# A change to a kernel

A Trainium2 kernel in raw Bass. Each change is traced through the code before it is run; then its result is given, and at the end why.

## The inputs

From the reference program:

~~~python
D_MODEL = 1024
BATCH = 1
SEQ = 256
DEPTH = 2
DEC_BATCH = 8
DEC_SEQ = 8
PAST_LEN = 1024
PAGE_SIZE = 128
N_EVEN = (DEPTH + 1) // 2
N_ODD = DEPTH // 2
H_A = 8
DK_A = 32
DV_A = 64
QK_A = H_A * 2 * DK_A
W_A = H_A * DV_A
A_COLS = 2 * QK_A + W_A
H_B = 8
N_B = 64
W_B = H_B * N_B
LORA_W = 64
LORA_A = 64
LORA_G = 128
B_COLS = 3 * W_B + LORA_W + LORA_A + LORA_G
IN_COLS_EVEN = A_COLS + B_COLS
MIX_EVEN = W_A + W_B
CHUNK = 128
G_C = 8
E_C = 2 * D_MODEL
CG = E_C // G_C
D_FF = 2816
N_EXPERTS = 8
TOP_K = 2
D_FF_E = 1408
Q_BLOCK = 128
RMS_EPS = 1e-6
LN_EPS = 1e-5
LNX_EPS = 64e-5
NEG_INF = -1e30
kernel_name = 'hybrid_diffattn_rwkv7_gmlp_moe_step'
~~~

The reference program's inputs, by name, type and shape:

~~~text
x_prompt: float32 [1, 256, 1024]
x_sample: float32 [8, 8, 1024]
cache_k: float32 [1, 80, 128, 8, 64]
cache_v: float32 [1, 80, 128, 8, 64]
state_wkv: float32 [1, 8, 8, 64, 64]
state_shift: float32 [1, 8, 1792]
page_table: int32 [8, 8]
c_prompt: float32 [1, 1024]
c_sample: float32 [8, 1024]
w_mod: float32 [2, 1024, 6144]
b_mod: float32 [2, 6144]
norm1_g: float32 [2, 1024]
norm2_g: float32 [2, 1024]
final_g: float32 [1024]
w_in_e: float32 [1, 1024, 3328]
w_out_e: float32 [1, 1024, 1024]
lam_q1: float32 [1, 32]
lam_k1: float32 [1, 32]
lam_q2: float32 [1, 32]
lam_k2: float32 [1, 32]
subln_g: float32 [1, 64]
mu_b: float32 [1, 1792]
w0: float32 [1, 512]
w_up: float32 [1, 64, 512]
a0: float32 [1, 512]
a_up: float32 [1, 64, 512]
g_up: float32 [1, 128, 512]
k_k: float32 [1, 512]
k_a: float32 [1, 512]
r_k: float32 [1, 8, 64]
lnx_g: float32 [1, 512]
lnx_b: float32 [1, 512]
w_in_o: float32 [1, 1024, 4096]
lnv_g: float32 [1, 2048]
lnv_b: float32 [1, 2048]
w_s: float32 [1, 8, 128, 128]
b_s: float32 [1, 8, 128]
w_out_o: float32 [1, 2048, 1024]
ffn_gate: float32 [1, 1024, 2816]
ffn_up: float32 [1, 1024, 2816]
ffn_down: float32 [1, 2816, 1024]
router_w: float32 [1, 1024, 8]
router_b: float32 [1, 8]
exp_gate: float32 [1, 8, 1024, 1408]
exp_up: float32 [1, 8, 1024, 1408]
exp_down: float32 [1, 8, 1408, 1024]
~~~

## The kernel

This version passes the check below. Parts that the changes do not touch are left out, as marked.

~~~python
import math
from contextlib import ExitStack
import concourse.bass as bass
import numpy as np
from concourse import mybir
F32 = mybir.dt.float32
F32R = mybir.dt.float32r
I32 = mybir.dt.int32
ALU = mybir.AluOpType
ACT = mybir.ActivationFunctionType
AX = mybir.AxisListType
ds = bass.ds
P = 128
D = 1024
KT = D // P
TP, NB, DS = 256, 8, 8
# ... lines 17 to 24 left out
EC, GC, CHUNK = 2048, 8, 128
DFF, DFE, NE = 2816, 1408, 8
FT, FE = DFF // P, DFE // P
RING = 4
SLOT = 22 * P
CAP = 128
# ... lines 31 to 39 left out
N_IN_O, N_OUT_O, N_EXP = 16, 8, FE + 4
# ... lines 41 to 47 left out
G_OUT_O = G_IN_O + N_IN_O
G_EXP = G_OUT_O + N_OUT_O
DONE0 = RING
READ0 = 2
S_IN_E = 0
S_GU = S_IN_E + N_IN_E
# ... lines 54 to 59 stand in the diff
    def at(self, name, turn=0):
        return turn * len(self.names) + (self.base + self.names.index(name) + 1)
def by_four(eng, n, body):
    full = n // RING
    if full > 1:
        with eng.Fori(0, full) as i:
            for k in range(RING):
                body(i * RING + k, k, i)
    elif full:
        for k in range(RING):
            body(k, k, 0)
    for k in range(n % RING):
        body(full * RING + k, k, full)
# ... lines 73 to 121 left out
def program(nc, ctx, a, o):
    def sb(name, shape, dt=F32):
        return ctx.enter_context(nc.sbuf_tensor(name, shape, dt))
    def sem(name):
        return ctx.enter_context(nc.semaphore(name))
    ring = sb("ring", [P, RING, SLOT])
# ... lines 128 to 135 left out
    cst, at = {}, 0
# ... lines 137 to 154 left out
    def split_tensor(name, at, *shape):
        assert at + int(np.prod(shape)) <= n_arena
        with ExitStack() as place:
            if at:
                place.enter_context(nc.sbuf_tensor(f"below_{name}", [P, at], F32))
            return place.enter_context(nc.sbuf_tensor(name, [P, *shape], F32R))
    hid_hi, hid_lo = (split_tensor(n, x * FT * T, FT, T) for x, n in enumerate(("hid_hi", "hid_lo")))
# ... lines 162 to 170 left out
    um_hi, um_lo = (split_tensor(n, at_um + x * (EC // P) * T, EC // P, T)
                    for x, n in enumerate(("um_hi", "um_lo")))
    ps = ctx.enter_context(nc.psum_tensor("ps", [P, 8, 512], F32))
    class Area:
        def __init__(self, at=0):
            self.at = at
        def take(self, *shape):
            n = int(np.prod(shape))
            v = arena[:, self.at:self.at + n]
            self.at += n
            assert self.at <= n_arena, (self.at, n_arena)
            if len(shape) == 2:
                v = v.rearrange("p (a b) -> p a b", b=shape[1])
            elif len(shape) == 3:
                v = v.rearrange("p (a b c) -> p a b c", b=shape[1], c=shape[2])
            return v
    ident, block64 = cst["ident"], cst["block64"]
# ... lines 188 to 190 left out
    landed = [sem(f"weights_landed{s}") for s in range(RING)]
    chunk_done, chunk_read = sem("chunk_done"), sem("chunk_read")
# ... lines 193 to 198 left out
    def wait_weights(eng, g0, k, i):
        eng.wait_ge(landed[slot(g0, k)], 16 * (use(g0, k, i) + 1))
    def wait_psum(eng, g0, c):
        eng.wait_ge(chunk_read, c + (g0 + 1))
    def wait_done(eng, g0, c):
        eng.wait_ge(chunk_done, c + (g0 + 1 + DONE0))
# ... lines 205 to 208 left out
    hi_ready, lo_ready = sem("weights_hi"), sem("weights_lo")
    def parts(s0, k, kt, n, stride=SLOT):
        at = ((s0 + k) % 2) * stride
        return [wsplit[:, x + at:x + at + kt * n].rearrange("p (k n) -> p k n", n=n)
                for x in (0, 2 * stride)]
    def split_hi(eng, copy, g0, s0, c, k, i, kt, n, stride=SLOT):
        wait_weights(eng, g0, k, i)
        eng.wait_ge(chunk_done, c + (g0 - 1 + DONE0))
        copy(parts(s0, k, kt, n, stride)[0], slot_view(g0, k, kt, n)).then_inc(hi_ready, 1)
    def split_lo(eng, g0, s0, c, k, i, kt, n, stride=SLOT):
        eng.wait_ge(hi_ready, c + (s0 + 1))
        hi, lo = parts(s0, k, kt, n, stride)
        eng.tensor_tensor(lo, slot_view(g0, k, kt, n), hi.bitcast(F32), ALU.subtract
                          ).then_inc(lo_ready, 1)
    def split_both(dve, g0, s0, n_chunks, kt, n, stride=SLOT):
        def body(c, k, i):
            split_hi(dve, nc.vector.tensor_copy, g0, s0, c, k, i, kt, n, stride)
            split_lo(dve, g0, s0, c, k, i, kt, n, stride)
        by_four(dve, n_chunks, body)
    def act_copy(out, in_):
        return nc.scalar.activation(out, in_, ACT.Copy)
    def split_hi_all(act, g0, s0, n_chunks, kt, n, stride=SLOT):
        by_four(act, n_chunks, lambda c, k, i: split_hi(act, act_copy, g0, s0, c, k, i, kt, n, stride))
    def split_lo_all(pool, g0, s0, n_chunks, kt, n, stride=SLOT):
        by_four(pool, n_chunks, lambda c, k, i: split_lo(pool, g0, s0, c, k, i, kt, n, stride))
    def three_passes(out, w, x, first, last):
        for p, (u, v) in enumerate(((w[0], x[0]), (w[0], x[1]), (w[1], x[0]))):
            mm = nc.tensor.matmul(out, u, v, start=first and p == 0, stop=last and p == 2)
        return mm
    silu_ready, modrow_ready, mod_turned, mod_ready = (
        sem("silu_ready"), sem("modrow_ready"), sem("mod_turned"), sem("mod_ready"))
    def mod_tensor(pe, g0, u, unit):
        pe.wait_ge(silu_ready, 1)
        pe.wait_ge(mod_ready, unit + 1)
        for k in range(4):
            wait_weights(pe, g0, k, u)
            if k == 0:
                pe.wait_ge(chunk_read, RING * u + (g0 + READ0))
# ... lines 247 to 252 left out
            mm.then_inc(chunk_done, 1)
# ... lines 254 to 257 left out
    def mod_scalar(act, g0, u, unit):
        act.wait_ge(chunk_done, RING * u + (g0 + RING + DONE0))
        act.wait_ge(mod_ready, unit + 1)
        nc.scalar.activation(modrow[:, :], ps[:, 5, 0:2 * P], ACT.Copy).then_inc(chunk_read, 4)
# ... lines 262 to 287 left out
        for kt in range(KT):
# ... lines 289 to 291 left out
    def norm_vector(dve, n, layer, sc, sh, mod_count):
# ... lines 293 to 311 left out
        else:
# ... lines 313 to 320 left out
            last = nc.vector.tensor_tensor(
                hs, hs, modT[:, layer, sh:sh + KT, 1:NC_].unsqueeze(3).to_broadcast(full), ALU.add)
        if n < 3:
# ... lines 324 to 326 left out
            last = nc.vector.tensor_tensor(hx_lo[:, :, :], hT[:, :, :], hx_hi[:, :, :].bitcast(F32),
# ... lines 328 to 344 left out
    def columns_tensor(pe, g0, n, kt, tiles, rhs, first_wait):
        first_wait(pe)
        def body(c, k, i):
            wait_weights(pe, g0, k, i)
            wait_psum(pe, g0, c)
            w = slot_view(g0, k, kt, tiles * P)
            for t in range(tiles):
                for q in range(kt):
                    mm = nc.tensor.matmul(ps[:, pbank(g0, k) + t, 0:T], w[:, q, t * P:t * P + P],
                                          rhs[:, q, :], start=q == 0, stop=q == kt - 1)
            mm.then_inc(chunk_done, 1)
        by_four(pe, n, body)
    def columns_split(pe, g0, s0, n, kt, tiles, x, first_wait, stride=SLOT):
        first_wait(pe)
        def body(c, k, i):
            pe.wait_ge(lo_ready, c + (s0 + 1))
            wait_psum(pe, g0, c)
            w = parts(s0, k, kt, tiles * P, stride)
            for t in range(tiles):
                for q in range(kt):
                    mm = three_passes(ps[:, pbank(g0, k) + t, 0:T],
                                      [v[:, q, t * P:t * P + P] for v in w],
                                      [v[:, q, :] for v in x], q == 0, q == kt - 1)
            mm.then_inc(chunk_done, 1)
        by_four(pe, n, body)
    def residual_vector(dve, g0, n, tiles, layer, gate):
        def body(c, k, i):
            dve.drain()
            wait_done(dve, g0, c)
            for t in range(tiles):
                if t:
                    dve.drain()
                residual_tile(dve, ps[:, pbank(g0, k) + t:pbank(g0, k) + t + 1, :], layer, gate,
                              c * tiles + t, chunk_read if t == tiles - 1 else None)
# ... lines 379 to 386 left out
    def in_e_scalar(act):
        def body(c, k, i):
            wait_done(act, G_IN_E, c)
            nc.scalar.activation(projT[:, ds(2 * c, 2), :],
                                 ps[:, pbank(G_IN_E, k):pbank(G_IN_E, k) + 2, 0:T],
                                 ACT.Copy).then_inc(chunk_read, 1)
# ... lines 393 to 400 left out
    for _ in range(2):
# ... lines 402 to 428 left out
    pa_pe = Steps(sem("pattn_pe"), ["prT0", "prT1", "o0", "o1"], 4)
    pa_dve = Steps(sem("pattn_dve"), ["pr0", "pr1", "values"])
    pa_max, pa_exp = sem("pattn_max"), sem("pattn_exp")
    pa_act = Steps(sem("pattn_act"), ["prTs0", "prTs1", "os0", "os1"], 4)
# ... lines 433 to 455 left out
    def vtok_scalar(act):
        act.wait_ge(vtok_pe, 1)
        nc.scalar.activation(Vtok[:, :, :], ps[:, 0:2, :], ACT.Copy).then_inc(vtok_act, 1)
# ... lines 459 to 504 left out
    def pattn_vector(dve, j, more):
# ... lines 506 to 508 left out
        for b in range(2):
# ... lines 510 to 519 left out
            for h2 in range(2):
                last = nc.vector.scalar_tensor_tensor(
# ... lines 522 to 525 left out
        nc.vector.tensor_copy(Vst[:, :, :], Vtok[:, :, ds(j * P, P)]).then_inc(pa_dve.sem, 1)
# ... lines 527 to 536 left out
    def pattn_scalar(act, j, more):
        for b in range(2):
            act.wait_ge(pa_pe.sem, pa_pe.at(f"prT{b}", j))
            nc.scalar.activation(prPT[b][:, :, :].rearrange("p a k -> p (a k)"),
                                 ps[:, 4 + 3 * b, :], ACT.Copy).then_inc(pa_act.sem, 1)
        for b in range(2):
            act.wait_ge(pa_pe.sem, pa_pe.at(f"o{b}", j))
            nc.scalar.activation(mixT[:, ds(j, 1), b * P:b * P + P],
                                 ps[:, 4 + 3 * b:5 + 3 * b, 0:P], ACT.Copy).then_inc(pa_act.sem, 1)
# ... lines 546 to 550 left out
    sa_dve = [Steps(sem(f"sattn_dve{i}"), ["smax", "cm", "om"]) for i in range(2)]
    sa_pe = [Steps(sem(f"sattn_pe{i}"), ["S", "PT", "O", "F"], 4) for i in range(2)]
    sa_act = [Steps(sem(f"sattn_act{i}"), ["vn", "exp", "pT", "ms"], 4) for i in range(2)]
    def sattn_pages(eng, par, i):
        for g in range(NPG):
            page = eng.value_load(ptab[0:1, ds(i * (2 * NPG) + (par * NPG + g), 1)],
                                  min_val=0, max_val=N_POOL - 1)
            if g == 0:
                eng.wait_ge(sa_pe[par].sem, sa_pe[par].at("S", i) - 4)
# ... lines 560 to 562 left out
        for g in range(NPG):
            page = eng.value_load(ptab[0:1, ds(i * (2 * NPG) + (par * NPG + g), 1)],
                                  min_val=0, max_val=N_POOL - 1)
            if g == 0:
                eng.wait_ge(sa_pe[par].sem, sa_pe[par].at("O", i) - 4)
            eng.dma_start(Vp[par][:, g, :], a["cache_v"][ds(page, 1)].rearrange("o p n -> p (o n)")
                          ).then_inc(v_landed[par], 16)
    def sattn_first_load(sp):
        sp.wait_ge(consts_in, 16 * N_CONST_LOADS)
        sp.wait_ge(shift_done, 1)
        sattn_pages(sp, 0, 0)
    def sattn_load(sp):
        sp.wait_ge(pa_pe.sem, pa_pe.at("o1", 3))
# ... lines 576 to 581 left out
        dve.wait_ge(sa_pe[par].sem, sa_pe[par].at("S", i) - 4)
# ... lines 583 to 588 left out
        dve.wait_ge(sa_pe[par].sem, sa_pe[par].at("S", i))
# ... lines 590 to 663 left out
        act.wait_ge(sa_pe[par].sem, sa_pe[par].at("S", i))
# ... lines 665 to 670 left out
    def sattn_scalar(act, i, more):
        for par in range(2):
# ... lines 673 to 677 left out
            nc.scalar.activation(prTs[par][:, :, :].rearrange("p g n -> p (g n)"),
                                 ps[:, 2 * par, :], ACT.Copy).then_inc(sa_act[par].sem, 1)
# ... lines 680 to 682 left out
            nc.scalar.activation(
                mixT[:, 0:4, ds(i * (2 * DS) + (TP + par * DS), DS)],
                ps[:, 2 * par + 1, 64:64 + 4 * DS].rearrange("p (j s) -> p j s", s=DS),
                ACT.Copy).then_inc(sa_act[par].sem, 1)
    sub = {n: sem(f"subnorm_{n}") for n in ("sq", "sum", "var", "root", "scale", "cast", "done")}
# ... lines 688 to 740 left out
    kv_stored, ones_ready = sem("outputs_stored"), sem("ones_ready")
# ... lines 742 to 748 left out
    def shift_vector(dve):
# ... lines 750 to 756 left out
        for m in range(14):
            last = nc.vector.scalar_tensor_tensor(pb[:, m, :], diff[:, m, :], mu[:, m:m + 1],
# ... lines 759 to 764 left out
    def rwkv_loads(pool):
        pool.wait_ge(sa_pe[0].sem, sa_pe[0].at("O", NB // 2 - 1))
        pool.wait_ge(kv_stored, 32)
        for dst, src in ((waup, a["wa_up"]), (gup, a["g_up"]), (scan_keep, a["scan_keep"]),
                         (S9[:, 1:9, :], a["s_init"])):
            pool.dma_start(dst, src).then_inc(rwkv_in, 16)
# ... lines 771 to 774 left out
    def rwkv_prep_scalar(act):
# ... lines 776 to 778 left out
        act.wait_ge(kv_stored, 32)
# ... lines 780 to 816 left out
    def rwkv_prep_vector(dve):
# ... lines 818 to 853 left out
        nc.vector.tensor_tensor(mixT[:, 0:4, :], mixT[:, 0:4, :], ps[:, 0:4, 0:T], ALU.mult
                                ).then_inc(sub["done"], 1)
# ... lines 856 to 887 left out
    def rtile_vector(dve, part, i):
# ... lines 889 to 918 left out
        for s, src in (("s3", 2), ("s4", 3), ("s5", 1))[:3 - part]:
# ... lines 920 to 939 left out
        def chunk_matrices(cc):
# ... lines 941 to 944 left out
            for q in (0, 64):
                last = nc.vector.tensor_tensor(
# ... lines 947 to 983 left out
        for dst, src, s in ((ex1, cum, -KAPPA), (ex2, cum, KAPPA), (ex3, cumprev, -KAPPA)):
# ... lines 985 to 1017 left out
    def rtile_tensor(pe, part, i):
# ... lines 1019 to 1021 left out
        pe.wait_ge(sub["done"], 1)
        for b, src in ((0, stQ), (1, stK), (2, stB), (3, stV)):
# ... lines 1024 to 1131 left out
        pe.wait_ge(r_dve, D_.at("rw", i))
# ... lines 1133 to 1140 left out
    def rwkv_post_scalar(act):
# ... lines 1142 to 1144 left out
        nc.scalar.activation(gg[:, :, :], ps[:, 0:4, 0:T], ACT.Copy).then_inc(po["g_read"], 1)
# ... lines 1146 to 1227 left out
    def gu_tensor(pe):
        pe.wait_ge(h_ready, 2)
        def body(c, k, i):
            pe.wait_ge(lo_ready, c + (S_GU + 1))
            wait_psum(pe, G_GU, c)
            w = parts(S_GU, k, 2 * KT, P)
            for t in range(2):
                for q in range(KT):
                    mm = three_passes(ps[:, pbank(G_GU, k) + t, 0:T],
                                      [v[:, t * KT + q, :] for v in w],
                                      [hx_hi[:, q, :], hx_lo[:, q, :]], q == 0, q == KT - 1)
            mm.then_inc(chunk_done, 1)
        by_four(pe, N_GU, body)
    def gu_split_first(act):
        act.wait_ge(mix_ready, 1)
        act.wait_ge(kv_stored, 16 * 3)
        split_hi(act, act_copy, G_GU, S_GU, 0, 0, 0, 2 * KT, P)
    def gu_scalar(act):
        def body(c, k, i):
            if not (isinstance(c, int) and c == N_GU - 1):
                c1, k1 = c + 1, k + 1
                split_hi(act, act_copy, G_GU, S_GU, c1, k1, i, 2 * KT, P)
            wait_done(act, G_GU, c)
            act.wait_ge(hid_ready, c + 1)
            nc.scalar.activation(sgate[k % 2], ps[:, pbank(G_GU, k), 0:T], ACT.Silu
                                 ).then_inc(hid_act, 1)
        by_four(act, N_GU, body)
    def gu_vector(dve):
        dve.drain().then_inc(hid_ready, 2)
        def body(c, k, i):
            h = htmp[:, k % 2:k % 2 + 1, :]
            hi = hid_hi[:, ds(c, 1), :]
            dve.wait_ge(hid_act, c + 1)
            nc.vector.tensor_tensor(h, sgate[k % 2].unsqueeze(1),
                                    ps[:, pbank(G_GU, k) + 1:pbank(G_GU, k) + 2, 0:T], ALU.mult
                                    ).then_inc(chunk_read, 1)
            dve.drain()
            nc.vector.tensor_copy(hi, h)
            dve.drain()
            nc.vector.tensor_tensor(hid_lo[:, ds(c, 1), :], h, hi.bitcast(F32), ALU.subtract)
            dve.drain().then_inc(hid_ready, 1)
        by_four(dve, N_GU, body)
    aO = Area(0)
    uT = aO.take(EC // P, T)
# ... lines 1272 to 1290 left out
    def odd_loads(pool):
        pool.wait_ge(x_ready, 3)
        for dst, src in ((lnvg, a["lnv_g"].partition_broadcast(P)),
# ... lines 1294 to 1298 left out
            pool.dma_start(dst, src).then_inc(odd_in, 16)
    def in_o_tensor(pe):
        columns_split(pe, G_IN_O, S_IN_O, 8, KT, 2, (hx_hi, hx_lo), lambda e: e.wait_ge(h_ready, 3),
                      KT * 256)
        def body(c, k, i):
            g0, s0 = G_IN_O + 8, S_IN_O + 8
            pe.wait_ge(lo_ready, c + (s0 + 1))
            wait_psum(pe, g0, c)
            w = parts(s0, k, KT, 2 * P, KT * 256)
            for n in range(3):
                rows = P if n < 2 else TS
                for q in range(KT):
                    mm = three_passes(
                        ps[0:rows, pbank(g0, k) + n // 2, (n % 2) * 256:(n % 2) * 256 + 256],
                        [v[:, q, n * P:n * P + rows] for v in (hx_hi, hx_lo)],
                        [v[:, q, :] for v in w], q == 0, q == KT - 1)
            mm.then_inc(chunk_done, 1)
        by_four(pe, 8, body)
    def in_o_scalar(act):
        def body_u(c, k, i):
            wait_done(act, G_IN_O, c)
            b = pbank(G_IN_O, k)
            nc.scalar.activation(uT[:, ds(2 * c, 2), :], ps[:, b:b + 2, 0:T], ACT.Gelu
                                 ).then_inc(chunk_read, 1)
        by_four(act, 8, body_u)
        act.drain().then_inc(u_ready, 1)
        def body_v(c, k, i):
# ... lines 1326 to 1330 left out
            nc.scalar.activation(vtk[0:TS, 2, ds(c * 256, 256)], ps[0:TS, b + 1, 0:256], ACT.Gelu
                                 ).then_inc(chunk_read, 1)
# ... lines 1333 to 1344 left out
    def v_norm_vector(dve):
# ... lines 1346 to 1352 left out
        def statistics(c):
            dve.wait_ge(chunk_read, G_IN_O + 8 + c + 1 + READ0)
# ... lines 1355 to 1378 left out
        for rows, n in parts_:
            last = nc.vector.scalar_tensor_tensor(aggr[rows, n, 2:3], aggr[rows, n, 0:1], -1.0,
                                                  aggr[rows, n, 1:2], ALU.mult, ALU.mult)
        last.then_inc(lnv_scale, 1)
        for half in range(2):
# ... lines 1384 to 1388 left out
            for n in range(2):
                last = nc.vector.tensor_tensor(vtk[:, n, cols], vtk[:, n, cols], lnvb[:, cols],
# ... lines 1391 to 1400 left out
    def mixed_tensor(pe):
        pe.wait_ge(odd_masked, 1)
        for m in range(EC // P):
            g = m // 2
            if m % (EC // P // 2) == 0:
                pe.wait_ge(v_ready, 1 + m // (EC // P // 2))
                pe.wait_ge(v_ready_sample, 1 + m // (EC // P // 2))
# ... lines 1408 to 1414 left out
    def mixed_vector(dve):
        dve.wait_ge(u_ready, 1)
        for m in range(EC // P):
            dve.wait_ge(mixed_mm, m + 1)
            nc.vector.tensor_tensor(mtmp[:, m % 2, :], ps[:, 4 + m % 4, 0:T], bsB[:, m // 2, :],
                                    ALU.add).then_inc(mixed_rd, 1)
# ... lines 1421 to 1449 stand in the diff
    cmpA = aE.take(3, 64)
    cmpB = aE.take(3, 64)
    beaten = aE.take(3, NE)
    sel = aE.take(3, NE + 1)
    gate = aE.take(3, NE + 1)
    rank = aE.take(3, NE + 1)
    tot = aE.take(NE)
    r1 = aE.take(3)
    r2 = aE.take(3)
    rounds_f = aE.take(2)
    router_in = sem("router_loads")
    rt_pe = Steps(sem("router_pe"), ["logits", "lgtok", "h2a", "h2b", "h2c", "rank"])
    rt_act = Steps(sem("router_act"), ["lgT", "h2a", "h2b", "h2c", "exp"])
    rt_dve = Steps(sem("router_dve"), ["max", "gate", "rounds"])
# ... lines 1464 to 1472 stand in the diff
        pool.dma_start(rbB, a["router_b"].partition_broadcast(P)).then_inc(router_in, 16)
    def router_tensor(pe):
        pe.wait_ge(router_in, 32)
        pe.wait_ge(h_ready, 4)
        for q in range(KT):
            mm = nc.tensor.matmul(ps[0:NE, 0, 0:T], rw[:, q, :], hT[:, q, :], start=q == 0,
# ... lines 1479 to 1481 left out
        for n in range(3):
            rows = P if n < 2 else TS
            mm = nc.tensor.transpose(ps[0:rows, 1, n * NE:n * NE + NE], lgT[0:NE, n * P:n * P + rows],
                                     ident[0:NE, 0:NE])
# ... lines 1486 to 1502 left out
    def router_scalar(act):
        act.wait_ge(rt_pe.sem, rt_pe.at("logits"))
        nc.scalar.activation(lgT[0:NE, :], ps[0:NE, 0, 0:T], ACT.Copy).then_inc(rt_act.sem, 1)
# ... lines 1506 to 1513 left out
    def router_vector(dve):
# ... lines 1515 to 1526 left out
        nc.vector.tensor_tensor(ex[:, :, :], lg[:, :, :], r1.unsqueeze(2).to_broadcast([P, 3, NE]),
                                ALU.subtract).then_inc(rt_dve.sem, 1)
# ... lines 1529 to 1571 left out
    def rounds(eng):
        eng.wait_ge(rt_dve.sem, rt_dve.at("rounds"))
        return eng.value_load(rounds_i[0:1, 0:1], min_val=1, max_val=3)
    def each_expert(eng, body, after_round=None):
        n = rounds(eng)
        with eng.Fori(0, n) as r:
            with eng.Fori(0, NE) as e:
                body(e, r * NE + e)
            if after_round is not None:
                after_round()
    S_BASE = [len([g for g in range(G_EXP) if g % RING == s]) for s in range(RING)]
    def expert_slot(j):
        return (G_EXP + j) % RING
    def expert_use(j, turn):
        s = expert_slot(j)
# ... lines 1587 to 1592 stand in the diff
                rows = P if n < 2 else TS
                mm = nc.tensor.matmul(ps[:, 4 + q // 4, (q % 4) * CAP:(q % 4) * CAP + CAP],
                                      h2tok[0:rows, n, q * P:q * P + P], Psel[0:rows, n, :],
                                      start=n == 0, stop=n == 2)
        mm.then_inc(ex_pe.sem, 1)
    def scatter_tensor(pe, hf, done):
        for q in range(4):
            m = 4 * hf + q
# ... lines 1601 to 1623 stand in the diff
                    scatter_tensor(pe, 1, ex_pe.sem)
                if j == 2:
                    pe.wait_ge(ex_dve.sem, ex_dve.at("accB", t))
                    for n in range(3):
                        rows = P if n < 2 else TS
                        mm = nc.tensor.transpose(ps[:, 6, n * P:n * P + rows], Pgat[0:rows, n, :],
                                                 ident[0:rows, 0:rows])
# ... lines 1631 to 1673 stand in the diff
            act.drain().then_inc(ex_act.sem, 1)
        each_expert(act, body)
        act.drain().then_inc(last_ye, 1)
    def select_vector(dve, e):
        for n in range(3):
            nc.vector.tensor_scalar(Psel[:, n, :], cst["iota"], rank[:, n, ds(e, 1)],
                                    sel[:, n, ds(e, 1)], ALU.is_equal, ALU.mult)
        dve.drain()
        for n in range(3):
            last = nc.vector.tensor_scalar(Pgat[:, n, :], Psel[:, n, :], gate[:, n, ds(e, 1)],
# ... lines 1684 to 1688 left out
    def expert_vector(dve):
        nc.vector.memset(ye, 0.0)
        nc.vector.memset(PgT, 0.0)
# ... lines 1692 to 1714 stand in the diff
        accumulate_vector(1)
        dve.drain()
        for m in range(KT):
# ... lines 1718 to 1720 left out
    def load_weights(sp):
        def phase(g0, n, w, c0=0):
            size = w.shape[2]
            def body(c, k, i):
                sp.wait_ge(chunk_done, c + (g0 + 1))
                sp.dma_start(ring[:, slot(g0, k), 0:size],
                             w[ds(c + c0, 1)].rearrange("o p n -> p (o n)")
                             ).then_inc(landed[slot(g0, k)], 16)
            by_four(sp, n, body)
# ... lines 1730 to 1732 left out
        sattn_first_load(sp)
        phase(G_MOD1 + N_MOD_ATTN - 4, 4, a["w_mod"], N_MOD_A + N_MOD_ATTN - 4)
        sattn_load(sp)
        phase(G_MOD1 + N_MOD_ATTN, N_MOD_B - N_MOD_ATTN, a["w_mod"], N_MOD_A + N_MOD_ATTN)
        phase(G_OUT_E, N_OUT_E, a["w_out_e"])
        phase(G_GU, N_GU, a["ffn_gu"])
# ... lines 1739 to 1760 stand in the diff
        (attc, a["attc"]), (lamw[:, :, :].rearrange("p a k -> p (a k)"), a["lamv"].partition_broadcast(P)),
        (ptab[:, :], a["page_table"])]
    N_CONST_LOADS = len(CONST_LOADS) + 1
    block = ctx.enter_context(nc.Block())
    @block.sync
    def _(sp):
        sp.dma_start(cT[:, :, :], a["c_t"]).then_inc(inputs_in, 16)
        sp.dma_start(consts[:, :], a["consts"]).then_inc(inputs_in, 16)
        sp.dma_start(xT[:, :, :], a["x_t"]).then_inc(inputs_in, 16)
        load_weights(sp)
        sp.wait_ge(h_ready, 5)
        sp.dma_start(o["y"], hT[:, :, :]).then_inc(stores, 16)
        sp.wait_ge(stores, 16)
    @block.gpsimd
    def _(pool):
        for dst, src in CONST_LOADS:
            pool.dma_start(dst, src).then_inc(consts_in, 16)
        pool.dma_start(shift_in[:, :, :], a["shift"]).then_inc(consts_in, 16)
        pool.wait_ge(proj_ready, 1)
        pool.dma_start(o["k"], projT[:, 4:8, :]).then_inc(kv_stored, 16)
        pool.dma_start(o["v"], projT[:, 8:12, :]).then_inc(kv_stored, 16)
# ... lines 1782 to 1786 left out
        pool.dma_start(o["wkv"], S9[:, :, :]).then_inc(kv_stored, 16)
        pool.wait_ge(kv_stored, 16 * 3)
        pool.wait_ge(mix_ready, 1)
        split_lo_all(pool, G_GU, S_GU, N_GU, 2 * KT, P)
        split_lo_all(pool, G_DN, S_DN, N_DN, FT, P)
        odd_loads(pool)
        v_norm_sample(pool)
# ... lines 1794 to 1804 stand in the diff
        nc.scalar.activation(cT[:, :, :], cT[:, :, :], ACT.Silu).then_inc(silu_ready, 1)
        norm0 = norm_scalar
        with act.Fori(0, 2) as u:
# ... lines 1808 to 1832 left out
        norm_scalar(act, 2)
        in_o_scalar(act)
        split_hi_all(act, G_OUT_O, S_OUT_O, 2, *out_o_kn)
# ... lines 1836 to 1841 stand in the diff
    @block.vector
    def _(dve):
        nc.vector.memset(ones[:, :], 1.0).then_inc(ones_ready, 1)
        dve.drain().then_inc(mod_ready, 1)
        dve.drain().then_inc(chunk_read, READ0)
# ... lines 1847 to 1876 left out
        residual_vector(dve, G_DN, N_DN, 1, 0, G2)
        norm_vector(dve, 2, 1, SC1, SH1, 12)
        v_norm_vector(dve)
# ... lines 1880 to 1885 stand in the diff
    @block.tensor
    def _(pe):
        pe.drain().then_inc(chunk_done, DONE0)
# ... lines 1889 to 1914 left out
        columns_split(pe, G_DN, S_DN, N_DN, FT, 1, (hid_hi, hid_lo),
                      lambda e: e.wait_ge(hid_ready, N_GU + 2))
        norm_tensor(pe, 2)
# ... lines 1918 to 1924 stand in the diff
        norm_tensor(pe, 4)
def kernel(**inputs):
# ... lines 1927 to 1929 left out
    def tiles(w, cols):
        k, m = w.shape
        return w.reshape(k // P, P, m // cols, cols).transpose(2, 1, 0, 3).reshape(m // cols, P, -1)
    def columns(v):
        return v.reshape(-1, P).T
    x = np.concatenate([n["x_prompt"].reshape(TP, D), n["x_sample"].reshape(TS, D)])
    c = np.concatenate([n["c_prompt"], n["c_sample"], np.zeros((32 - NC_, D), np.float32)])
    k, v = n["cache_k"][0], n["cache_v"][0]
# ... lines 1938 to 1944 stand in the diff
        "consts": np.concatenate(list(const_columns().values()), 1),
        "attc": attention_constants(),
        "scan_keep": scan_mask(),
        "gains": np.stack([columns(g) for g in (n["norm1_g"][0], n["norm2_g"][0], n["norm1_g"][1],
                                                n["norm2_g"][1], n["final_g"])], 1),
        "b_mod": n["b_mod"].reshape(2, 48, P).transpose(2, 0, 1),
        "colsE": np.concatenate(
            [columns(n["mu_b"][0])] + [columns(n[q].reshape(-1)) for q in
             ("w0", "a0", "k_k", "k_a", "r_k", "lnx_g", "lnx_b")]
            + [np.tile(n["subln_g"][0], 2)[:, None]] + [np.zeros((P, 31), np.float32)], 1),
        "lamv": np.stack([n[q][0] for q in ("lam_q1", "lam_k1", "lam_q2", "lam_k2")]).reshape(-1),
        "page_table": n["page_table"].reshape(1, -1),
        "shift": n["state_shift"][0].reshape(NB, 14, P).transpose(2, 1, 0),
# ... lines 1958 to 1960 left out
        "wa_up": np.concatenate([n["w_up"][0], n["a_up"][0]]),
        "g_up": n["g_up"][0],
        "w_mod": n["w_mod"].reshape(2, 4, 2, P, 6, D).transpose(0, 4, 1, 3, 2, 5).reshape(48, P, -1),
        "w_in_e": tiles(n["w_in_e"][0], 256),
        "w_out_e": tiles(n["w_out_e"][0], 256),
        "ffn_gu": gu.reshape(FT, P, -1),
        "ffn_down": tiles(n["ffn_down"][0], P),
        "w_in_o": tiles(wo, 256),
        "lnv_g": n["lnv_g"][0], "lnv_b": n["lnv_b"][0],
        "b_s": np.concatenate([n["b_s"][0], n["b_s"][0], np.tile(n["b_s"][0][:, :DS], (1, NB))], 1).reshape(-1),
        "w_s": ws,
        "w_s8": np.tile(ws[:DS, :, :DS], (NB, 1, NB)),
# ... lines 1973 to 1979 stand in the diff
                "wkv": [P, NC_, 256], "cv": [TS, EC]}
    nc = _bacc.Bacc("TRN2", target_bir_lowering=False, num_devices=1)
# ... lines 1982 to 2001 left out
~~~

## The check

Each version is built for the chip and then run in the instruction-level simulator with its race detector on. The run must end, and the outputs must be finite and agree with the reference within bounds. A version can fail by a data race, a semaphore race, a deadlock, NaN or inf, wrong values, a read of memory that it has not written, or a refusal by the build. The simulator fills memory that was never written with NaN and refuses most reads of bytes that still belong to an earlier tile.

## Change 1, to the kernel above

~~~diff
--- before.py
+++ after.py
@@ -54,6 +54,7 @@
 S_DN = S_GU + N_GU
 S_IN_O = S_DN + N_DN
 S_OUT_O = S_IN_O + N_IN_O
+S_EXP = S_OUT_O + N_OUT_O
 class Steps:
     def __init__(self, sem, names, base=0):
         self.sem, self.names, self.base = sem, names, base
@@ -1421,29 +1422,39 @@
             dve.drain()
             nc.vector.tensor_tensor(uT[:, m, :], uT[:, m, :], mtmp[:, m % 2, :], ALU.mult
                                     ).then_inc(gated, 1)
+        mixed_lo(dve, range(LO_POOL, EC // P), gated_lo_v)
     def mixed_scalar(act):
         act.wait_ge(v_ready_sample, 2)
         for m in range(EC // P):
             act.wait_ge(gated, m + 1)
             nc.scalar.activation(um_hi[:, m, :], uT[:, m, :], ACT.Copy).then_inc(gated_hi, 1)
-    def mixed_pool(pool):
-        for m in range(EC // P):
-            pool.wait_ge(gated_hi, m + 1)
-            pool.tensor_tensor(um_lo[:, m, :], uT[:, m, :], um_hi[:, m, :].bitcast(F32),
-                               ALU.subtract).then_inc(gated_lo, 1)
-    gated, gated_hi, gated_lo = sem("gated"), sem("gated_hi"), sem("gated_lo")
-    aE = Area(0)
+    def mixed_lo(eng, tiles, done):
+        for m in tiles:
+            eng.wait_ge(gated_hi, m + 1)
+            eng.tensor_tensor(um_lo[:, m, :], uT[:, m, :], um_hi[:, m, :].bitcast(F32),
+                              ALU.subtract).then_inc(done, 1)
+    gated, gated_hi = sem("gated"), sem("gated_hi")
+    gated_lo, gated_lo_v = sem("gated_lo_pool"), sem("gated_lo_vector")
+    LO_POOL = 9
+    ESLOTS = 3
+    wexp = split_tensor("wexp", 0, 2 * ESLOTS * SLOT)
+    at_xg = 2 * ESLOTS * SLOT
+    xg_hi, xg_lo = (split_tensor(n, at_xg + x * KT * CAP, KT, CAP)
+                    for x, n in enumerate(("xg_hi", "xg_lo")))
+    at_he = at_xg + 2 * KT * CAP
+    he_hi, he_lo = (split_tensor(n, at_he + x * FE * CAP, FE, CAP)
+                    for x, n in enumerate(("he_hi", "he_lo")))
+    aE = Area(at_he + 2 * FE * CAP)
+    rw = aE.take(KT, NE)
+    rbB = aE.take(NE)
     h2tok = aE.take(3, D)
     acc = aE.take(KT, T)
-    xg = aE.take(KT, CAP)
-    hidE = aE.take(FE, CAP)
-    sgE = [aE.take(CAP) for _ in range(2)]
+    sgE = [aE.take(P) for _ in range(2)]
+    htok = [aE.take(P) for _ in range(2)]
     ye = aE.take(D)
     PgT = aE.take(T)
     Psel = aE.take(3, CAP)
     Pgat = aE.take(3, CAP)
-    rw = aE.take(KT, NE)
-    rbB = aE.take(NE)
     lgT = aE.take(T)
     lg = aE.take(3, NE)
     ex = aE.take(3, NE)
@@ -1464,9 +1475,16 @@
     EX0 = 1
     ex_pe = Steps(sem("expert_pe"), ["scatterA", "scatterB", "turned", "gather"], EX0)
     ex_dve = Steps(sem("expert_dve"), ["accA", "accB", "select"], EX0)
-    ex_act = Steps(sem("expert_act"), ["PgT", "xg", "ye"], EX0)
-    silu_e, hid_e = sem("expert_silu"), sem("expert_hidden")
-    moe_over = sem("experts_over")
+    ex_act = Steps(sem("expert_act"), ["PgT", "xg", "ye"], EX0 + 1)
+    silu_e, mult_e, turn_e = sem("expert_silu"), sem("expert_product"), sem("expert_hidden_turned")
+    hid_hi_e, hid_e = sem("expert_hidden_hi"), sem("expert_hidden")
+    xg_lo_e = sem("expert_gathered_lo")
+    lo_v, lo_g = sem("expert_weights_lo_vector"), sem("expert_weights_lo_gpsimd")
+    def expert_pool(pool):
+        def body(e, t):
+            for j in BY_POOL:
+                expert_lo(pool, j, t, lo_g)
+        each_expert(pool, body)
     def router_loads(pool):
         pool.wait_ge(x_ready, 4)
         pool.dma_start(rw[:, :, :], a["router_w"]).then_inc(router_in, 16)
@@ -1587,6 +1605,31 @@
         per = len([q for q in range(N_EXP) if expert_slot(q) == s])
         before = len([q for q in range(j) if expert_slot(q) == s])
         return turn * per + (S_BASE[s] + before + 1)
+    BY_POOL = (2, 6, 10) + tuple(range(FE, N_EXP))
+    BY_DVE = tuple(j for j in range(N_EXP) if j not in BY_POOL)
+    def chunk_shape(j):
+        return (KT, 2 * P) if j < FE else (FE, 256)
+    def expert_parts(j):
+        kt, n = chunk_shape(j)
+        at = (j % ESLOTS) * SLOT
+        return [wexp[:, x + at:x + at + kt * n].rearrange("p (k n) -> p k n", n=n)
+                for x in (0, ESLOTS * SLOT)]
+    def expert_raw(j):
+        kt, n = chunk_shape(j)
+        return ring[:, expert_slot(j), 0:kt * n].rearrange("p (k n) -> p k n", n=n)
+    def expert_hi(act, j, t):
+        act.wait_ge(landed[expert_slot(j)], 16 * expert_use(j, t))
+        act.wait_ge(chunk_done, N_EXP * t + (G_EXP + j + 1 - ESLOTS + DONE0))
+        act_copy(expert_parts(j)[0], expert_raw(j)).then_inc(hi_ready, 1)
+    def expert_lo(eng, j, t, done):
+        eng.wait_ge(hi_ready, N_EXP * t + (S_EXP + j + 1))
+        hi, lo = expert_parts(j)
+        eng.tensor_tensor(lo, expert_raw(j), hi.bitcast(F32), ALU.subtract).then_inc(done, 1)
+    def wait_parts(pe, j, t):
+        if j in BY_POOL:
+            pe.wait_ge(lo_g, t * len(BY_POOL) + (BY_POOL.index(j) + 1))
+        else:
+            pe.wait_ge(lo_v, t * len(BY_DVE) + (BY_DVE.index(j) + 1))
     def gather_tensor(pe):
         for q in range(KT):
             for n in range(3):
@@ -1601,23 +1644,28 @@
             mm = nc.tensor.matmul(ps[:, 4 + q, 0:T], ye[:, m * P:m * P + P], PgT, start=True,
                                   stop=True)
         mm.then_inc(done, 1)
+    def turn_hidden(pe, j, t):
+        pe.wait_ge(mult_e, FE * t + (j + 1))
+        pe.wait_ge(hid_e, FE * t + (j + 1))
+        nc.tensor.transpose(ps[:, 2 + j % 2, 0:P], htok[j % 2], ident).then_inc(turn_e, 1)
     def expert_tensor(pe):
         pe.wait_ge(ex_dve.sem, EX0)
         gather_tensor(pe)
         def body(e, t):
             pe.wait_ge(ex_act.sem, 3 * t + EX0)
+            pe.wait_ge(xg_lo_e, t + 1)
             for j in range(FE):
-                g = G_EXP + j
-                pe.wait_ge(landed[expert_slot(j)], 16 * expert_use(j, t))
-                pe.wait_ge(chunk_read, N_EXP * t + (g + 1))
-                w = ring[:, expert_slot(j), 0:2 * KT * P].rearrange("p (k n) -> p k n", n=P)
-                for gu in range(2):
-                    for q in range(KT):
-                        mm = nc.tensor.matmul(ps[:, j % 2, gu * CAP:gu * CAP + CAP],
-                                              w[:, gu * KT + q, :], xg[:, q, :], start=q == 0,
-                                              stop=q == KT - 1)
+                wait_parts(pe, j, t)
+                pe.wait_ge(chunk_read, N_EXP * t + (G_EXP + j + 1))
+                w = expert_parts(j)
+                for q in range(KT):
+                    mm = three_passes(ps[:, j % 2, 0:2 * P], (xg_hi[:, q, :], xg_lo[:, q, :]),
+                                      [v[:, q, :] for v in w], q == 0, q == KT - 1)
                 mm.then_inc(chunk_done, 1)
+                if j:
+                    turn_hidden(pe, j - 1, t)
                 if j == 0:
+                    pe.wait_ge(ex_act.sem, 3 * t + (EX0 + 1))
                     scatter_tensor(pe, 0, ex_pe.sem)
                 if j == 1:
                     pe.wait_ge(ex_dve.sem, ex_dve.at("accA", t))
@@ -1631,43 +1679,60 @@
                     mm.then_inc(ex_pe.sem, 1)
             pe.wait_ge(ex_dve.sem, ex_dve.at("select", t))
             gather_tensor(pe)
+            turn_hidden(pe, FE - 1, t)
             pe.wait_ge(hid_e, FE * t + (FE + 2))
             for j in range(4):
-                g = G_EXP + FE + j
-                pe.wait_ge(landed[expert_slot(FE + j)], 16 * expert_use(FE + j, t))
-                pe.wait_ge(chunk_read, N_EXP * t + (g + 1))
-                w = ring[:, expert_slot(FE + j), 0:FE * 256].rearrange("p (k n) -> p k n", n=256)
+                wait_parts(pe, FE + j, t)
+                pe.wait_ge(chunk_read, N_EXP * t + (G_EXP + FE + j + 1))
+                w = expert_parts(FE + j)
                 for q in range(FE):
-                    mm = nc.tensor.matmul(ps[:, 2 + j % 2, 0:256], hidE[:, q, :], w[:, q, :],
-                                          start=q == 0, stop=q == FE - 1)
+                    mm = three_passes(ps[:, 2 + j % 2, 0:256], (he_hi[:, q, :], he_lo[:, q, :]),
+                                      [v[:, q, :] for v in w], q == 0, q == FE - 1)
                 mm.then_inc(chunk_done, 1)
         each_expert(pe, body)
-        pe.wait_ge(ye_zero, 1)
+        pe.wait_ge(last_gathered, 1)
         pe.wait_ge(last_ye, 1)
         scatter_tensor(pe, 0, last_pe)
         pe.wait_ge(last_acc, 1)
         scatter_tensor(pe, 1, last_pe)
-    ye_zero, last_ye, last_acc, last_pe = (sem("ye_zero"), sem("last_ye"), sem("last_acc"),
-                                           sem("last_scatter"))
+    ye_zero, last_gathered, last_ye, last_acc, last_pe = (
+        sem("ye_zero"), sem("last_gathered"), sem("last_ye"), sem("last_acc"), sem("last_scatter"))
     def gathered_scalar(act):
-        nc.scalar.activation(xg[:, :, :].rearrange("p (a k) c -> p a (k c)", a=2), ps[:, 4:6, :],
-                             ACT.Copy).then_inc(ex_act.sem, 1)
+        act_copy(xg_hi[:, :, :].rearrange("p (a k) c -> p a (k c)", a=2), ps[:, 4:6, :]
+                 ).then_inc(ex_act.sem, 1)
+    def gathered_vector(dve, t):
+        dve.wait_ge(ex_act.sem, 3 * t + EX0)
+        hi, lo = (v[:, :, :].rearrange("p (a k) c -> p a (k c)", a=2) for v in (xg_hi, xg_lo))
+        nc.vector.tensor_tensor(lo, ps[:, 4:6, :], hi.bitcast(F32), ALU.subtract
+                                ).then_inc(xg_lo_e, 1)
     def expert_scalar(act):
         act.wait_ge(ex_pe.sem, EX0)
         act.wait_ge(ye_zero, 1)
         gathered_scalar(act)
+        act.drain().then_inc(ex_act.sem, 1)
+        def hidden_hi(j, t):
+            act.wait_ge(turn_e, FE * t + (j + 1))
+            act_copy(he_hi[:, j, :], ps[:, 2 + j % 2, 0:CAP]).then_inc(hid_hi_e, 1)
         def body(e, t):
             for j in range(FE):
+                expert_hi(act, j + 2, t)
                 act.wait_ge(chunk_done, N_EXP * t + (G_EXP + j + 1 + DONE0))
-                act.wait_ge(hid_e, FE * t + (j + 1))
-                nc.scalar.activation(sgE[j % 2], ps[:, j % 2, 0:CAP], ACT.Silu
-                                     ).then_inc(silu_e, 1)
+                act.wait_ge(mult_e, FE * t + (j - 1)) if j > 1 else None
+                nc.scalar.activation(sgE[j % 2], ps[:, j % 2, 0:P], ACT.Silu).then_inc(silu_e, 1)
+                if j:
+                    hidden_hi(j - 1, t)
                 if j == 3:
                     act.wait_ge(ex_pe.sem, ex_pe.at("turned", t))
                     nc.scalar.activation(PgT, ps[:, 6, 0:T], ACT.Copy).then_inc(ex_act.sem, 1)
+            expert_hi(act, FE + 2, t)
             act.wait_ge(ex_pe.sem, ex_pe.at("gather", t))
             gathered_scalar(act)
+            hidden_hi(FE - 1, t)
             for j in range(4):
+                if j == 0:
+                    expert_hi(act, FE + 3, t)
+                elif j < 3:
+                    expert_hi(act, j - 1, t + 1)
                 act.wait_ge(chunk_done, N_EXP * t + (G_EXP + FE + j + 1 + DONE0))
                 nc.scalar.activation(ye[:, j * 256:j * 256 + 256], ps[:, 2 + j % 2, 0:256],
                                      ACT.Copy).then_inc(chunk_read, 1)
@@ -1692,23 +1757,37 @@
         dve.drain().then_inc(ye_zero, 1)
         select_vector(dve, 0)
         dve.drain().then_inc(hid_e, 2)
+        gathered_vector(dve, 0)
+        def hidden_lo(j, t):
+            dve.wait_ge(hid_hi_e, FE * t + (j + 1))
+            nc.vector.tensor_tensor(he_lo[:, j, :], ps[:, 2 + j % 2, 0:CAP],
+                                    he_hi[:, j, :].bitcast(F32), ALU.subtract).then_inc(hid_e, 1)
         def body(e, t):
             for j in range(FE):
+                if j + 2 in BY_DVE:
+                    expert_lo(nc.vector, j + 2, t, lo_v)
                 dve.wait_ge(silu_e, FE * t + (j + 1))
-                nc.vector.tensor_tensor(hidE[:, j, :], sgE[j % 2], ps[:, j % 2, CAP:2 * CAP],
+                nc.vector.tensor_tensor(htok[j % 2], sgE[j % 2], ps[:, j % 2, P:2 * P],
                                         ALU.mult).then_inc(chunk_read, 1)
-                dve.drain().then_inc(hid_e, 1)
+                dve.drain().then_inc(mult_e, 1)
+                if j:
+                    hidden_lo(j - 1, t)
                 if j < 2:
                     dve.wait_ge(ex_pe.sem, ex_pe.at("scatterA" if j == 0 else "scatterB", t))
                     accumulate_vector(j).then_inc(ex_dve.sem, 1)
                 if j == 3:
                     dve.wait_ge(ex_pe.sem, ex_pe.at("turned", t))
                     select_vector(dve, e + 1)
+            hidden_lo(FE - 1, t)
+            gathered_vector(dve, t + 1)
+            for j in range(2):
+                expert_lo(nc.vector, j, t + 1, lo_v)
         def after_round():
             dve.drain()
             nc.vector.tensor_scalar(rank[:, :, :], rank[:, :, :], -float(CAP), None, ALU.add)
             dve.drain()
         each_expert(dve, body, after_round)
+        dve.drain().then_inc(last_gathered, 1)
         dve.wait_ge(last_pe, 1)
         accumulate_vector(0).then_inc(last_acc, 1)
         dve.wait_ge(last_pe, 2)
@@ -1739,22 +1818,28 @@
         phase(G_DN, N_DN, a["ffn_down"])
         phase(G_IN_O, N_IN_O, a["w_in_o"])
         phase(G_OUT_O, N_OUT_O, a["w_out_o"])
+        def load(j, e, t):
+            s = expert_slot(j)
+            back = [q for q in range(j) if expert_slot(q) == s]
+            if back:
+                need = back[-1] + 1
+            else:
+                need = max([q for q in range(N_EXP) if expert_slot(q) == s][-1] + 1 - N_EXP,
+                           j - RING + 1)
+            sp.wait_ge(chunk_done, N_EXP * t + (G_EXP + DONE0 + need))
+            if j < FE:
+                src, size = a["exp_gu"][ds(e * FE + j, 1)], 2 * KT * P
+            else:
+                src, size = a["exp_down"][ds(e * 4 + (j - FE), 1)], FE * 256
+            sp.dma_start(ring[:, s, 0:size], src.rearrange("o p n -> p (o n)")
+                         ).then_inc(landed[s], 16)
         def body(e, t):
-            for j in range(N_EXP):
-                s = expert_slot(j)
-                back = [q for q in range(j) if expert_slot(q) == s]
-                if back:
-                    need = back[-1] + 1
-                else:
-                    need = max([q for q in range(N_EXP) if expert_slot(q) == s][-1] + 1 - N_EXP,
-                               j - RING + 1)
-                sp.wait_ge(chunk_done, N_EXP * t + (G_EXP + DONE0 + need))
-                if j < FE:
-                    src, size = a["exp_gu"][ds(e * FE + j, 1)], 2 * KT * P
-                else:
-                    src, size = a["exp_down"][ds(e * 4 + (j - FE), 1)], FE * 256
-                sp.dma_start(ring[:, s, 0:size], src.rearrange("o p n -> p (o n)")
-                             ).then_inc(landed[s], 16)
+            for j in range(2, N_EXP):
+                load(j, e, t)
+            for j in range(2):
+                load(j, e + 1, t + 1)
+        for j in range(2):
+            load(j, 0, 0)
         each_expert(sp, body)
     CONST_LOADS = [
         (gains[:, :, :], a["gains"]), (bmod[:, :, :], a["b_mod"]), (colsE[:, :], a["colsE"]),
@@ -1794,11 +1879,12 @@
         pool.wait_ge(v_ready_sample, 2)
         pool.dma_start(o["cv"], vtk[0:TS, 2, :]).then_inc(kv_stored, 16)
         split_lo_all(pool, G_OUT_O, S_OUT_O, 2, *out_o_kn)
-        mixed_pool(pool)
+        mixed_lo(pool, range(LO_POOL), gated_lo)
         split_lo_all(pool, G_OUT_O + 2, S_OUT_O + 2, N_OUT_O - 2, *out_o_kn)
         pool.wait_ge(kv_stored, 16 * 4)
         pool.wait_ge(shift_stored, 16)
         router_loads(pool)
+        expert_pool(pool)
     @block.scalar
     def _(act):
         act.wait_ge(inputs_in, 48)
@@ -1836,6 +1922,9 @@
         mixed_scalar(act)
         split_hi_all(act, G_OUT_O + 2, S_OUT_O + 2, N_OUT_O - 2, *out_o_kn)
         norm_scalar(act, 3)
+        act.wait_ge(kv_stored, 16 * 4)
+        for j in range(2):
+            expert_hi(act, j, 0)
         router_scalar(act)
         expert_scalar(act)
         norm_scalar(act, 4)
@@ -1880,6 +1969,9 @@
         mixed_vector(dve)
         residual_vector(dve, G_OUT_O, N_OUT_O, 1, 1, G1)
         norm_vector(dve, 3, 1, SC2, SH2, 12)
+        dve.wait_ge(kv_stored, 16 * 4)
+        for j in range(2):
+            expert_lo(nc.vector, j, 0, lo_v)
         router_vector(dve)
         expert_vector(dve)
         norm_vector(dve, 4, None, 0, 0, 12)
@@ -1918,7 +2010,8 @@
         in_o_tensor(pe)
         mixed_tensor(pe)
         columns_split(pe, G_OUT_O, S_OUT_O, N_OUT_O, EC // P, 1, (um_hi, um_lo),
-                      lambda e: e.wait_ge(gated_lo, EC // P), KT * 256)
+                      lambda e: (e.wait_ge(gated_lo, LO_POOL),
+                                 e.wait_ge(gated_lo_v, EC // P - LO_POOL)), KT * 256)
         norm_tensor(pe, 3)
         router_tensor(pe)
         expert_tensor(pe)
@@ -1938,7 +2031,8 @@
     wo = n["w_in_o"][0]
     ws = n["w_s"][0].transpose(2, 0, 1)
     gu = np.stack([tiles(n["ffn_gate"][0], P), tiles(n["ffn_up"][0], P)], 2)
-    eg = np.stack([np.stack([tiles(n[w][0][e], P) for e in range(NE)]) for w in ("exp_gate", "exp_up")], 3)
+    eg = np.stack([np.stack([tiles(n[w][0][e], P).reshape(FE, P, KT, P) for e in range(NE)])
+                   for w in ("exp_gate", "exp_up")], 4)
     given = {
         "x_t": x.reshape(T, KT, P).transpose(2, 1, 0),
         "c_t": c.reshape(32, KT, P).transpose(2, 1, 0),
@@ -1973,7 +2067,7 @@
         "w_out_o": tiles(n["w_out_o"][0], P),
         "router_w": n["router_w"][0].reshape(KT, P, NE).transpose(1, 0, 2),
         "router_b": n["router_b"][0],
-        "exp_gu": eg.reshape(NE * FE, P, -1),
+        "exp_gu": np.concatenate([eg.reshape(NE * FE, P, -1), eg[0, 0:2].reshape(2, P, -1)]),
         "exp_down": np.concatenate([tiles(n["exp_down"][0][e], 256) for e in range(NE)]),
     }
     returned = {"y": [P, KT, T], "k": [P, 4, T], "v": [P, 4, T], "shift": [P, 14, NC_],
~~~

### Trace

1. Hunks in order.
 - `S_EXP` added.
 - `mixed_lo` splits `um_lo` between Pool (m 0..8, `gated_lo`) and DVE (m 9..15, `gated_lo_v`).
 - Arena relaid: `wexp` (3 hi and 3 lo slots), `xg_hi/lo`, `he_hi/lo`, then `aE`, with `rw`/`rbB` first and `htok` new.
 - `ex_act` base becomes 2; new semaphores; `expert_pool`.
 - `expert_hi`, `expert_lo`, `wait_parts`; `turn_hidden` in banks 2/3.
 - `expert_tensor`, `expert_scalar`, `expert_vector` rewritten; `last_gathered` replaces the PE wait on `ye_zero`.
 - Sync loads chunks 0 and 1 one turn ahead. Act and DVE prefetch after norm 3. `exp_gu` interleaves gate and up and gains two rows.

2. Is `um_lo` complete before PE reads it? Pool increments 9 times and DVE 7. `e.wait_ge(gated_lo, LO_POOL)` and `EC // P - LO_POOL` ask for 9 and 7. Each write waits for `gated_hi` m+1, so its inputs exist. Closed.

3. Space: `wexp` is 2·3·2816 = 16896 words; `xg` 2048 brings 18944; `he` 2816 brings 21760. The printed `aE` takes add about 9200 words, ending near 31000. `n_arena` is left out, as are the lines placing the arena; the sum cannot be compared with it, nor can the placement of `split_tensor("wexp", 0, ...)` be checked.

4. Do the early Act and DVE writes hit live bytes? Chunks 0 and 1 lie within hi words 0..5631 and lo words 8448..14079. `uT` is consumed in making the `um` operands, and those are consumed by out_o. The `chunk_done` wait for j=0 is G_EXP−2+DONE0, two chunks short, so it alone does not cover them. `norm_scalar(act, 3)` precedes it, and norm 3 follows the last residual, though its wait lines are left out. The `cv` store is covered by `kv_stored, 16 * 4`. Could the shift store, which neither engine waits for, read here? `hid_hi` is 22·320 = 7040 words from 0 and `hid_lo` runs to 14080, so both ranges were already overwritten during gu. The later slot-2 writes come in the expert body, behind router data that Pool loads after `shift_stored`.

5. Weight slots. N_EXP is 15 and 15 % 3 = 0, so slot j%3 continues across turns. `expert_hi(j)` waits for 15t+G_EXP+j−2+4, which is completion of chunk j−3, the last user of the slot. For j=0 at t+1 that is chunk 12 of t. Correct. Act's order is 0,1 up front, then 2..12 from `j + 2`, 13, 14, then 0,1 of t+1, so `hi_ready` 15t+S_EXP+j+1 matches. `BY_POOL` has 7 entries (2,6,10,11..14), in Pool's order. `BY_DVE` has 8 (0,1,3,4,5,7,8,9); DVE issues 0,1, then 3,4,5,7,8,9, then the next 0,1. `t * 8 + idx + 1` agrees.

6. Raw ring slots. Load order 0,1 | 2..14, 0,1 | ... keeps each `landed` count ordered. For j=0 of the next turn, the slot's last user is 12, need = 13−15 = −2, hence chunk 12 done; that implies lo and hi have read the raw bytes. j=1 gives chunk 13; j=3 gives max(−3, 0) = 0. Last turn: e+1 = 8 reads rows 88 and 89 of 90, supplied by `eg[0, 0:2]`. Act and DVE consume that extra pair, so no DMA is left unawaited.

7. Host layout: each `tiles` result becomes (11,128,8,128). Stacking experts, then `4`, gives (8,11,128,8,2,128): gate and up side by side for each k, as `(KT, 2 * P)` expects. Matmul [128,128] by [128,256] puts tokens on partitions; Silu takes 0:P and the product P:2P. The transpose restores hidden-by-token for `he_hi`. Shapes agree.

8. `ex_act`: the gathered copy gives 1 and the drain 2; in turn t PgT is 3t+3, xg 3t+4, ye 3t+5. PE's body waits 3t+1: at t=1, 4 is xg. Scatter waits 3t+2: at t=1, 5 is ye. At t=0, the drain's 2 follows Act's `ye_zero` wait, covering the memsets. `gathered_vector(dve, t + 1)` waits 3t+4. Correct.

9. Banks 4 and 5: Act reads, then DVE after `ex_act`; PE scatters only after `xg_lo_e` t+1. On exit, `last_gathered` follows DVE's final read, so the final scatter is safe too. `xg` is overwritten only after the new gather, which PE issues after its chunk matmuls; the Trainium skill's TensorE page says matmuls complete in program order.

10. Banks 2 and 3: `turn_hidden(j)` waits `hid_e` 11t+j+1 with 2 given free, so 11t+j−1 lows are done, including j−2. For j=0, the last bank user is a down chunk of t−1. Turn_hidden(0) comes after chunk 1's `chunk_read` 15t+G_EXP+2; with READ0 = 2 that is 15t+G_EXP reads, all earlier chunks. Down chunk 0 waits 11t+13, all eleven lows. The PSUM page's collision warning concerns same-bank overlap; Act and DVE share a bank only through `hid_hi_e` or `silu_e`.

11. Scratch reuse. `htok[j%2]`: DVE has passed hidden_lo(j−2), which follows that transpose. `sgE`: Act waits `mult_e` 11t+j−1, product j−2; for j=0 and 1, the prior turn's hidden_hi(10) covers it. `he_hi` at t+1 follows Act's wait on the last down chunk.

12. Deadlock? Turn start: chunk 0, silu 0, product 0, scatterA, accA. Chunk 1, then transpose 0; Act silu 1, hidden_hi(0); DVE hidden_lo(0), then scatterB. Middle j=5: Act expert_hi(7) needs chunk 4, load(7) needs chunk 3, DVE lo(7) follows; PE chunk 5 has lo(5) from trip 3. End: PE chunk 10, transpose 9, select, gather, transpose 10. Act expert_hi(13) needs chunk 10, copies gather, hidden_hi(10). Down 0; expert_hi(14) needs chunk 11. Then expert_hi(0) needs down 1, whose bank 3 is free; expert_hi(1) needs down 2, which needs Act's read of down 0. No cycle appears.

13. `chunk_read` has two incrementing engines, but the first down read needs `hid_e` after DVE's product 10, and the next turn's product needs a silu after Act's down reads. Order is fixed.

14. Operands: Pool touches only SBUF; each `gathered_vector`/`hidden_lo` has one PSUM input; F32R splits use the bitcast form already used. Pool reads `rounds_i` only after `rt_dve.at("rounds")`.

15. Weighing: no fault is established. The riskiest new access is the early write to `wexp` over arena bytes, closed by norm 3 with `act.wait_ge(kv_stored, 16 * 4)` and its DVE twin. What remains is the unseen arena size and placement. The forecast is a pass.

Verdict before the run: it passes the check (chance of passing: 77 in 100).

### Result

The version passed the check.

## Why change 1 passed

A near version failed with a data race:

~~~text
PsumBankConflict: PSUM bank conflict (core 0): PE WRITE(ps) and the earlier DVE READ(ps) both use PSUM bank 4, partitions 0-31, and nothing orders them: the earlier instruction is DVE instruction #1278 and engine PE is only synchronized with DVE instructions through #1277.
Prior Instruction I-5455 : DVE TensorTensor wait:S[expert_act]>=R[DVE_tmp_5452] out=[dt.float32r@xg_lo_set:[[1024, 128], [1, 1024]]] in=[dt.float32@ps_set+2048:[[4096, 128], [1, 1024]], dt.float32@xg_hi_set:[[1024, 128], [1, 1024]]] op=AluOpType.subtract  update:S[expert_gathered_lo]++1
[cut]
~~~

From that version to this one:

~~~diff
--- before.py
+++ after.py
@@ -1691,11 +1691,11 @@
                 mm.then_inc(chunk_done, 1)
         each_expert(pe, body)
-        pe.wait_ge(ye_zero, 1)
+        pe.wait_ge(last_gathered, 1)
         pe.wait_ge(last_ye, 1)
         scatter_tensor(pe, 0, last_pe)
         pe.wait_ge(last_acc, 1)
         scatter_tensor(pe, 1, last_pe)
-    ye_zero, last_ye, last_acc, last_pe = (sem("ye_zero"), sem("last_ye"), sem("last_acc"),
-                                           sem("last_scatter"))
+    ye_zero, last_gathered, last_ye, last_acc, last_pe = (
+        sem("ye_zero"), sem("last_gathered"), sem("last_ye"), sem("last_acc"), sem("last_scatter"))
     def gathered_scalar(act):
         act_copy(xg_hi[:, :, :].rearrange("p (a k) c -> p a (k c)", a=2), ps[:, 4:6, :]
@@ -1788,4 +1788,5 @@
             dve.drain()
         each_expert(dve, body, after_round)
+        dve.drain().then_inc(last_gathered, 1)
         dve.wait_ge(last_pe, 1)
         accumulate_vector(0).then_inc(last_acc, 1)
~~~

The near version broke at the exit from the expert loop. The last turn gathers into `ps[:, 4:6, :]`, and two engines then read those banks: ScalarE in `gathered_scalar`, then VectorE in `gathered_vector(dve, t + 1)`. After the loop, `scatter_tensor(pe, 0, last_pe)` writes `ps[:, 4 + q, 0:T]`, so banks 4 and 5 again.

Inside the loop, `pe.wait_ge(xg_lo_e, t + 1)` orders the next turn's scatter after the VectorE read. After the last turn no body follows to make that wait.

The near version waited there for `ye_zero`, which VectorE raises once, before the loop. `last_ye` comes from ScalarE and says nothing of the VectorE subtract. The message names this pair: the PE write on bank 4 against the `TensorTensor` that updates `expert_gathered_lo`, with PE synchronized only through DVE #1277, one short of #1278.

In this version `dve.drain().then_inc(last_gathered, 1)` follows `each_expert` on VectorE, and PE waits `last_gathered` before the scatter. The rule, from the PSUM page and the message: two engines' accesses to one bank and quadrant must be ordered, reads included.

The trace in hindsight. The forecast was right. Step 9 decided it: "On exit, `last_gathered` follows DVE's final read".

Step 10's count stands: 11t+j+1 less 2 is 11t+j−1 lows, which does include j−2. Its last sentence is false in the word "only": Act and DVE also share banks 4 and 5, through `ex_act`, as step 9 says. 

Steps 3 and 4 rested on left-out lines: the size `n_arena`, the arena's place and the waits of norm 3. The result settles in the simulator that the build finds space and that the early `wexp` writes are ordered; it says nothing of the chip.

Step 15 named the early `wexp` write as riskiest, while the near version broke at the loop's exit.

To carry over. When a change adds a second engine's read of a PSUM bank inside a loop, check the first write to that bank after the loop: a wait made only at the head of the next turn does not protect the exit.
